# A change to a kernel

A Trainium2 kernel in Tile for eight cores. Each change is traced through the code before it is run; then its result is given, and at the end why.

## The inputs

From the reference program:

~~~python
D_MODEL = 2048
BATCH = 1
SEQ = 256
DEPTH = 1
CHUNK = 64
EPS = 1e-6
SSM_D_INNER = 2048
SSM_HEAD_DIM = 64
SSM_HEADS = SSM_D_INNER // SSM_HEAD_DIM
SSM_GROUPS = 4
SSM_HEADS_PER_GROUP = SSM_HEADS // SSM_GROUPS
SSM_STATE = 128
SSM_CONV = 4
SSD_CHUNK = 64
SSM_CONV_DIM = SSM_D_INNER + 2 * SSM_GROUPS * SSM_STATE
ATTN_HEADS = 16
ATTN_HEAD_DIM = 128
ATTN_D = ATTN_HEADS * ATTN_HEAD_DIM
IDX_HEADS = 16
IDX_HEAD_DIM = 64
TOPK_MAX = 256
ATTN_SCALE = ATTN_HEAD_DIM ** -0.5
IDX_SCALE = (IDX_HEAD_DIM ** -0.5) * (IDX_HEADS ** -0.5)
N_BRANCHES = 2
IN_SPLITS = (
    SSM_D_INNER,
    SSM_CONV_DIM,
    SSM_HEADS,
    ATTN_D,
    ATTN_D,
    ATTN_D,
    ATTN_D,
    IDX_HEADS * IDX_HEAD_DIM,
    IDX_HEAD_DIM,
    IDX_HEADS,
    N_BRANCHES * D_MODEL,
)
D_IN = sum(IN_SPLITS)
BRANCH_IN = SSM_D_INNER + ATTN_D
kernel_name = "hybrid_ssd_dsa_gated_block"
_drawn_inputs = setup_float32
def setup_float32(seed: int = 0) -> dict:
    key = jax.random.key(0)
    ks = jax.random.split(key, 14)
    f32 = jnp.float32
    x = jax.random.normal(ks[0], (BATCH, SEQ, D_MODEL), f32)
    w_in = jax.random.normal(ks[1], (DEPTH, D_MODEL, D_IN), f32) * D_MODEL ** -0.5
    conv_w = jax.random.normal(ks[2], (DEPTH, SSM_CONV, SSM_CONV_DIM), f32) * SSM_CONV ** -0.5
    conv_b = jax.random.normal(ks[3], (DEPTH, SSM_CONV_DIM), f32) * 0.02
    dt0 = jnp.exp(jax.random.uniform(ks[4], (DEPTH, SSM_HEADS), f32, np.log(1e-3), np.log(1e-1)))
    dt_bias = dt0 + jnp.log(-jnp.expm1(-dt0))
    a_log = jnp.log(jax.random.uniform(ks[5], (DEPTH, SSM_HEADS), f32, 1.0, 16.0))
    d_skip = 1.0 + 0.1 * jax.random.normal(ks[6], (DEPTH, SSM_HEADS), f32)
    gn_m = 1.0 + 0.02 * jax.random.normal(ks[7], (DEPTH, SSM_D_INNER), f32)
    gate_bias = 0.02 * jax.random.normal(ks[8], (DEPTH, N_BRANCHES * D_MODEL), f32)
    w_branch = jax.random.normal(ks[9], (DEPTH, BRANCH_IN, D_MODEL), f32) * (BRANCH_IN // N_BRANCHES) ** -0.5
    w_out = jax.random.normal(ks[10], (DEPTH, D_MODEL, D_MODEL), f32) * D_MODEL ** -0.5
    norm_in = 1.0 + 0.02 * jax.random.normal(ks[11], (DEPTH, D_MODEL), f32)
    norm_final = 1.0 + 0.02 * jax.random.normal(ks[12], (D_MODEL,), f32)
    return {"x": x, "w_in": w_in, "conv_w": conv_w, "conv_b": conv_b, "dt_bias": dt_bias,
            "a_log": a_log, "d_skip": d_skip, "gn_m": gn_m, "gate_bias": gate_bias,
            "w_branch": w_branch, "w_out": w_out, "norm_in": norm_in, "norm_final": norm_final}
def setup_float32(seed=0):
    import zlib
    import numpy as np
    out = dict(_drawn_inputs(seed))
    spreads = {}
    factors = {'conv_b': 13.696,
     'gn_m': 85.09,
     'gate_bias': 8.0,
     'norm_in': 3.484,
     'norm_final': 24.634,
     'd_skip': 49.142}
    for name, (base, spread) in spreads.items():
        noise = np.random.default_rng([zlib.crc32(name.encode()), seed]).standard_normal(out[name].shape)
        drawn = base * np.exp(spread * noise) if base else spread * noise
        out[name] = __import__('jax').numpy.asarray(drawn.astype(out[name].dtype))
    for name, factor in factors.items():
        out[name] = (out[name] * factor).astype(out[name].dtype)
    return out
def setup_inputs():
    return {k: jnp.asarray(v).astype(jnp.bfloat16) for k, v in setup_float32(0).items()}
~~~

## The kernel

This version passes the check below. Parts that the changes do not touch are left out, as marked.

~~~python
from contextlib import ExitStack
import numpy as np
import ml_dtypes
from concourse import mybir, bass
from concourse.masks import make_identity
BF = mybir.dt.bfloat16
F32 = mybir.dt.float32
ALU = mybir.AluOpType
ACT = mybir.ActivationFunctionType
AX = mybir.AxisListType
GROUPS = [list(range(8))]
NEG = -1e30
ATTN_SCALE = 128 ** -0.5
SHARD = ("core_a", "core_b", "hbm")
C_Z, C_X, C_B, C_C, C_DT = 0, 2048, 4096, 4608, 5120
C_Q, C_K, C_V, C_GA = 5152, 7200, 9248, 11296
C_QI, C_KI, C_GM, C_GB = 13344, 14368, 14448, 16496
def input_shard_spec():
    return {
        "x": (None, None, SHARD),
        "norm_in": (None, SHARD),
        "w_branch": (None, None, SHARD),
        "w_out": (None, None, SHARD),
        "gn_m": (None, SHARD),
        "dt_bias": (None, SHARD),
        "a_log": (None, SHARD),
        "d_skip": (None, SHARD),
        "norm_final": (SHARD,),
    }
# ... lines 30 to 44 left out
        hh, g = divmod(i, 2)
# ... lines 46 to 53 left out
def _visible():
    rows = []
    for r in range(8):
        for t in list(range(64 + 8 * r, 72 + 8 * r)) + list(range(128 + 16 * r, 144 + 16 * r)):
            rows.append(np.where(np.arange(256) < (t // 64 + 1) * 64, 0.0, NEG))
    return np.stack(rows).astype(ml_dtypes.bfloat16)
def kernel(tc, ins, outs):
# ... lines 61 to 63 left out
    const_d = nc.inline_tensor(const_np, name="consts")
    vis_d = nc.inline_tensor(_visible(), name="vis")
    with ExitStack() as es:
        P = es.enter_context(tc.sbuf_pool(name="sb", bufs=1))
        W = es.enter_context(tc.sbuf_pool(name="wk", bufs=2))
        W8 = es.enter_context(tc.sbuf_pool(name="w8", bufs=9))
        PS = es.enter_context(tc.psum_pool(name="ps", bufs=6))
        PT = es.enter_context(tc.psum_pool(name="pt", bufs=2))
        def ps_tile(shape):
            return PS.tile([128, 512], F32, name="mm")[: shape[0], : shape[1]]
        def tpose(out_dtype):
            t = PT.tile([128, 512], F32, name="tp")[:]
            return t.bitcast(BF) if out_dtype == BF else t
        def w8():
            return W8.tile([128, 16, 256], BF, name="w8")
        qown = P.tile([128, 8, 24], BF, name="qown")
        bcA = P.tile([128, 8, 256], BF, name="bcA")
        bias0 = P.tile([128, 128], BF, name="bias0")
        bias1 = P.tile([128, 256], BF, name="bias1")
        ssall = P.tile([128, 8, 2], F32, name="ssall")
        ymA = [P.tile([128, 8, 256], BF, name=f"ymA{j}") for j in range(2)]
        yaA = P.tile([128, 8, 512], BF, name="yaA")
        mgA = [[P.tile([128, 8, 128], BF, name=f"mgA{t}{c}") for c in range(2)] for t in range(2)]
        finA = [P.tile([128, 8, 256], BF, name=f"finA{t}") for t in range(2)]
        xTs = [P.tile([128, 8, 256], BF, name=f"xT{j}") for j in range(2)]
        ssX = P.tile([128, 9, 2], F32, name="ssX")
        ssE = [P.tile([128, 17], F32, name=f"ssE{t}") for t in range(2)]
        ssA = [s[:, 0:16].rearrange("p (r o) -> p r o", o=2) for s in ssE]
        t1 = P.tile([128, 2, 2, 128], F32, name="t1")
        wrm = t1[:].rearrange("p a b c -> p (a b c)").bitcast(BF)[:, 0:512]
        nc.vector.memset(wrm, 0.0)
        ident = P.tile([128, 128], BF, name="ident")
        make_identity(nc, ident[:])
        ident = ident[:]
# ... lines 98 to 102 left out
        kA = P.tile([64, 8, 32], F32, name="kA")
        wA = P.tile([16, 8, 24], F32, name="wA")
        dA = P.tile([128, 8, 8], F32, name="dA")
        kT = P.tile([128, 2, 256], BF, name="kTi")
        for h in range(2):
            nc.vector.memset(kT[64 - 64 * h:128 - 64 * h, h, :], 0.0)
        wMl = P.tile([128, 2, 128], BF, name="wMl")
        nc.vector.memset(wMl[:, :, 112:128], 0.0)
        shared = [*xTs, ssX, kA, wA, dA, kT, qown, bcA, bias0, bias1, ssall, *ymA, yaA, *mgA[0], *mgA[1], *finA, *ssE]
        cc = es.enter_context(tc.collective(replica_groups=GROUPS, shared_outs=[s[:] for s in shared], sems=22))
        es.enter_context(tc.manual_schedule())
        def gather(k, *pairs, **pat):
            pat = pat or {"repeat": "R p f -> S p R f"}
            inc = sum(cc.remote_dma_broadcast_einops(dst, src, remote_sem=cc.sems[k], **pat) for dst, src in pairs)
            cc.wait_inc(cc.sems[k], inc, acquire=[dst for dst, _ in pairs])
        pw = PT.tile([128, 512], F32, name="tp")
        def warm_up(n):
            for _ in range(n):
                nc.tensor.matmul(pw[:], lhsT=wrm[:, 0:128], rhs=wrm, start=True, stop=True)
        xres = P.tile([128, 2, 256], BF, name="xres")
        gcol = P.tile([128, 2], BF, name="gcol")
        cst = P.tile([128, const_np.shape[1]], BF, name="cst")
        nc.vector.memset(cst[:, off["selh"][0]:], 0.0)
        nc.scalar.dma_start(out=xres[:], in_=x[0].rearrange("(t p) d -> p t d", p=128))
        with nc.allow_non_contiguous_dma(reason="per-channel scalars"):
            nc.scalar.dma_start(out=gcol[:], in_=ins["norm_in"][0].rearrange("(k p) -> p k", p=128))
        pid = nc.sync.partition_id()
        warm = P.tile([128, 1], F32, name="warm")
        nc.scalar.activation(warm[:], t1[:, 0, 0, 0:1], ACT.Tanh)
        def C(name, rows=128):
            o, n = off[name]
            return cst[:rows, o:o + n]
        wv = w_in[0].rearrange("(k p) c -> p k c", p=128)
        queue = []
        def stream(out, in_, small=False, after=None):
            d = nc.sync.dma_start(out=out, in_=in_)
            if small:
                return
            if after is None and len(queue) >= 4:
                after = queue[-4]
            if after is not None:
                tc.add_manual_dep(d.ins, after.ins.name,
                                  mybir.DependencyInfo(mybir.DependencyClass.Sync, mybir.DependencyReason.DATA), reason="loads in flight")
            queue.append(d)
        def load_k(t, src, split):
            step = 16 // split
            for s in range(split):
                stream(t[:, s * step:(s + 1) * step, :], src[:, s * step:(s + 1) * step, :])
            return t
        def load_w(o):
            return load_k(w8(), wv[:, :, bass.ds(o, 256)], 4)
        wX, wZ = w8(), w8()
        by_parity = [slice(8 * i + j, 8 * i + j + 7, 2) for j in range(2) for i in range(2)]
        def load_part(w, o, s, after=None):
            stream(w[:, by_parity[s], :], wv[:, by_parity[s], bass.ds(pid * 256 + o, 256)], after=after)
        load_part(wX, C_X, 0)
        load_part(wX, C_X, 1)
        q = nc.gpsimd
        rows1 = P.tile([120, 128], BF, name="rows1")
        rows2 = P.tile([128, 128], BF, name="rows2")
        q.memset(rows2[:], 0.0)
        warm_up(4)
        gT = P.tile([128, 2], F32, name="gT")
        nc.vector.tensor_copy(gT[:], gcol[:])
        ssx = P.tile([128, 2], F32, name="ssx")
        junk = P.tile([128, 2, 256], BF, name="junk")
        turned = [ps_tile([128, 256]).bitcast(BF)[:, 0:256] for _ in range(2)]
        mine = [P.tile([128, 256], BF, name=f"xTm{j}") for j in range(2)]
# ... lines 171 to 184 left out
        tc.add_manual_dep(odd.ins, queue[1].ins.name,
# ... lines 186 to 190 left out
        load_part(wX, C_X, 3, odd)
        stream(wMl[:, :, 0:80], wv[:, bass.ds(pid * 2, 2), C_KI:C_KI + 80], small=True)
        stream(wMl[:, :, 80:112], wv[:, bass.ds(pid * 2, 2), C_DT:C_DT + 32], small=True)
        load_part(wZ, C_Z, 2)
        load_part(wZ, C_Z, 3)
        wQ = load_w(pid * 256 + C_Q)
        wQI = load_k(P.tile([128, 16, 128], BF, name="wQI"), wv[:, :, bass.ds(pid * 128 + C_QI, 128)], 4)
        mhalf = P.tile([128, 2], F32, name="mhalf")
        q.memset(mhalf[:], -0.5)
        def rsqrt(out, total):
            nc.gpsimd.tensor_tensor(out, total, mhalf[:, :total.shape[1]], ALU.pow)
        rss = P.tile([128, 2], F32, name="rss")
        nc.vector.tensor_reduce(rss[:], ssX[:].rearrange("p r o -> p o r"), AX.X, ALU.add)
        rsqrt(rss[:], rss[:])
        hv = P.tile([128, 10], BF, name="hv")
# ... lines 206 to 211 left out
        vis = P.tile([24, 256], BF, name="vis_sb")
        q.dma_start(out=vis[:], in_=vis_d[bass.ds(pidp * 24, 24), :])
        ones = P.tile([128, 128], BF, name="ones")
        q.memset(ones[:], 1.0)
        u = P.tile([128, 3, 260], F32, name="u")
        q.memset(u[:, :, 0:4], 0.0)
        a3 = P.tile([128, 2, 128], BF, name="a3")
        wown = P.tile([128, 24], BF, name="wown")
        selw = P.tile([128, 4, 128], BF, name="selw")
        rel = P.tile([128, 4, 256], BF, name="rel")
        for pad in (a3, wown, selw, rel):
            q.memset(pad[:], 0.0)
        low = off["selh"][0]
        stream(cst[:, 0:low], const_d[:, 0:low], small=True)
        stream(cst[0:16, low:], const_d[0:16, low:], small=True)
        wK = load_w(pid * 256 + C_K)
        wBC = load_k(P.tile([128, 16, 128], BF, name="wBC"), wv[:, :, bass.ds((pid % 2) * 512 + (pid // 2) * 128 + C_B, 128)], 4)
        wVv = load_w(pid * 256 + C_V)
        wGA = load_w(pid * 256 + C_GA)
        wG = [load_w(pid * 256 + C_GM)]
        def xT(k, t0=0, t1=256):
            return xTs[k % 2][:, k // 2, t0:t1]
        def split2(cols, n):
            parts = P.tile([128, 2, 2], BF, name=f"{n}_s")
            nc.vector.tensor_copy(parts[:, 0, :], cols)
            nc.vector.tensor_tensor(parts[:, 1, :], cols, parts[:, 0, :], ALU.subtract)
            return parts
        def spread(parts):
            ps = ps_tile([128, 256])
            for t in range(2):
                for i in range(2):
                    nc.tensor.matmul(ps[:, t * 128:(t + 1) * 128], lhsT=parts[:, i, t:t + 1].to_broadcast([128, 128]), rhs=ident,
                                     start=i == 0, stop=i == 1)
            return ps
        def proj(w, c0, m, tok0=0, mid=None):
            ps = ps_tile([m, 256 - tok0])
            mid = {8: mid} if callable(mid) else mid or {}
            for k in range(16):
                if k in mid:
                    mid[k]()
                nc.tensor.matmul(ps, lhsT=w[:, k, c0:c0 + m], rhs=xT(k, tok0), start=k == 0, stop=k == 15)
            return ps
        def half2(ps, w, parity):
            for i in range(2):
                for c in range(2):
                    for k in range(8 * i + parity, 8 * i + parity + 7, 2):
                        nc.tensor.matmul(ps[c], lhsT=w[:, k, c * 128:(c + 1) * 128], rhs=xT(k), start=k == 0, stop=k == 15)
        def proj2(w, mids=()):
            ps = [ps_tile([128, 256]) for _ in range(2)]
            for kq in range(4):
                if kq in mids:
                    mids[kq]()
                for c in range(2):
                    for k in range(4 * kq, 4 * kq + 4):
                        nc.tensor.matmul(ps[c], lhsT=w[:, k, c * 128:(c + 1) * 128], rhs=xT(k), start=k == 0, stop=k == 15)
            return ps
        def normed_half(ps):
            half = W.tile([128, 256], F32, name="half")
            nc.vector.scalar_tensor_tensor(half[:], ps, 0.5, rb[:], ALU.mult, ALU.mult)
            return half
        def tanh(a):
            th = W.tile([128, 256], F32, name="th")
            nc.scalar.activation(th[:], a, ACT.Tanh)
            return th
        def silu_of(o, th, half):
            nc.vector.scalar_tensor_tensor(o[:], th[:], 1.0, half, ALU.add, ALU.mult)
        psX = [ps_tile([128, 256]) for _ in range(2)]
        psZ = [ps_tile([128, 256]) for _ in range(2)]
# ... lines 280 to 282 left out
        cw = P.tile([128, 4, 3], F32, name="cw")
        cbias = P.tile([128, 3], F32, name="cbias")
        rb = P.tile([128, 256], F32, name="rb")
        gbias = P.tile([128, 2, 2], F32, name="gbias")
        gn = P.tile([128, 2], F32, name="gn")
        hvf = P.tile([128, 10], F32, name="hvf")
        pidv = nc.vector.partition_id()
        def params():
            ps1 = tpose(BF)
            nc.tensor.transpose(ps1[:, 0:120], rows1[:], ident[0:120, 0:120])
            cwv = ps1[:, 0:96].rearrange("p (k b) -> p k b", b=24)
            nc.vector.tensor_scalar(cw[:, :, 0:2], cwv[:, :, bass.ds(pidv * 2, 2)], 0.5, None, ALU.mult)
            bcb = (pidv % 2) * 4 + pidv // 2 + 16
            nc.vector.tensor_scalar(cw[:, :, 2:3], cwv[:, :, bass.ds(bcb, 1)], 0.5, None, ALU.mult)
            nc.vector.tensor_scalar(cbias[:, 0:2], ps1[:, bass.ds(pidv * 2 + 96, 2)], 0.5, None, ALU.mult)
            nc.vector.tensor_scalar(cbias[:, 2:3], ps1[:, bass.ds(bcb + 96, 1)], 0.5, None, ALU.mult)
        rparts = split2(rss[:], "rsd")
        def rows():
            ps = spread(rparts)
            nc.vector.tensor_copy(rb[:], ps)
            ps2 = tpose(BF)
            nc.tensor.transpose(ps2[:, 0:128], rows2[:], ident)
            nc.vector.tensor_scalar(gbias[:], ps2[:, 0:32].rearrange("p (b c) -> p b c", c=16)[:, :, bass.ds(pidv * 2, 2)], 0.5, None, ALU.mult)
            nc.vector.tensor_copy(gn[:], ps2[:, 32:34])
        dtb, dcol = hvf[:, 0:4], hvf[:, 8:10]
        acc = [P.tile([128, 256], F32, name=f"acc{i}") for i in range(3)]
        cv = [P.tile([128, 256], BF, name=f"cv{i}") for i in range(3)]
        def conv_in(i, ps):
            nc.vector.tensor_tensor(u[:, i, 4:260], ps, rb[:], ALU.mult)
            nc.scalar.activation(acc[i][:], u[:, i, 4:260], ACT.Identity, scale=cw[:, 3, i:i + 1], bias=cbias[:, i:i + 1])
        def tap_x(i, k):
            prod = W.tile([128, 256], F32, name="prod")
            nc.scalar.activation(prod[:], u[:, i, 1 + k:257 + k], ACT.Copy, scale=cw[:, k, i:i + 1])
            nc.gpsimd.tensor_tensor(acc[i][:], acc[i][:], prod[:], ALU.add)
        def tap(i, k):
            nc.vector.scalar_tensor_tensor(acc[i][:], u[:, i, 1 + k:257 + k], cw[:, k, i:i + 1], acc[i][:], ALU.mult, ALU.add)
        params()
        rows()
        half2(psX, wX, 1)
        nc.vector.tensor_copy(hvf[:], hv[:])
        psM = ps_tile([128, 512])
        for j in range(2):
            nc.tensor.matmul(psM[:, 0:256], lhsT=wMl[:, j, :], rhs=mine[j][:], start=j == 0, stop=j == 1)
# ... lines 326 to 329 left out
        kpart = P.tile([64, 256], F32, name="kpart")
        wpart = P.tile([128, 8, 24], F32, name="wpart")
        dpart = P.tile([128, 8, 2, 4], F32, name="dpart")
# ... lines 333 to 343 left out
        aneg = P.tile([128, 4], F32, name="aneg")
        nc.scalar.activation(aneg[:], hvf[:, 4:8], ACT.Exp)
        conv_in(0, psX[0])
        conv_in(1, psX[1])
        ksum = P.tile([64, 32], F32, name="ksum")
        kmine = P.tile([64, 32], BF, name="kmine")
        nc.vector.tensor_reduce(ksum[:], kA[:].rearrange("p r f -> p f r"), AX.X, ALU.add)
        nc.vector.tensor_tensor(kmine[:], ksum[:], rb[0:64, bass.ds(pidv * 32, 32)], ALU.mult)
        gather(21, *[(kT[64 * h:64 * h + 64, h, :].rearrange("p (r f) -> p r f", r=8), kmine[:]) for h in range(2)])
        dsum = P.tile([128, 2, 4], F32, name="dsum")
        nc.vector.tensor_reduce(dsum[:].rearrange("p t h -> p (t h)"), dA[:].rearrange("p r f -> p f r"), AX.X, ALU.add)
        dtx = P.tile([128, 2, 4], F32, name="dtx")
        for t in range(2):
            nc.vector.scalar_tensor_tensor(dtx[:, t, :], dsum[:, t, :], rsd[:, t:t + 1], dtb, ALU.mult, ALU.add)
        dte = P.tile([128, 2, 4], F32, name="dte")
        nc.scalar.activation(dte[:], dtx[:], ACT.Abs)
        nc.scalar.activation(dte[:], dte[:], ACT.Exp, scale=-1.0)
        for k in range(3):
            tap_x(0, k)
        wsum = P.tile([16, 24], F32, name="wsum")
        nc.vector.tensor_reduce(wsum[:], wA[:].rearrange("p r f -> p f r"), AX.X, ALU.add)
        nc.vector.tensor_tensor(wown[0:16, 0:8], wsum[:, 0:8], rb[0:16, bass.ds(pidv * 8 + 64, 8)], ALU.mult)
        nc.vector.tensor_tensor(wown[0:16, 8:24], wsum[:, 8:24], rb[0:16, bass.ds(pidv * 16 + 128, 16)], ALU.mult)
        for k in range(3):
            tap(1, k)
        hz, thz = [], []
        for j in range(2):
            hz.append(normed_half(psZ[j]))
            thz.append(tanh(hz[j][:]))
        nc.scalar.activation(dte[:], dte[:], ACT.Ln, bias=1.0)
        nc.scalar.activation(warm[:], warm[:], ACT.Exp)
        thx = [tanh(acc[i][:]) for i in range(2)]
        pida = nc.scalar.partition_id()
        def qk_drain(ps, sc, name):
            o = P.tile([128, 256], BF, name=name)
            nc.vector.scalar_tensor_tensor(o[:], ps, sc, rb[:], ALU.mult, ALU.mult)
            return o
        psQ = proj2(wQ)
        zs = [P.tile([128, 256], F32, name=f"zs{j}") for j in range(2)]
        qT = [qk_drain(psQ[j], ATTN_SCALE, f"qT{j}") for j in range(2)]
        psq = proj(wQI, 0, 128, 64)
        qall = P.tile([128, 8, 24], BF, name="qall")
        nc.vector.tensor_copy(qall[:, :, 0:8], psq[:, 0:64].rearrange("p (s f) -> p s f", f=8))
        nc.vector.tensor_copy(qall[:, :, 8:24], psq[:, 64:192].rearrange("p (s f) -> p s f", f=16))
        gather(0, (qown[:], qall[:]), rearrange="R p S f -> S p R f")
        for j in range(2):
            silu_of(zs[j], thz[j], hz[j][:])
        dt = P.tile([128, 2, 4], F32, name="dt")
        dta = P.tile([128, 2, 4], F32, name="dta")
        d3 = P.tile([128, 2, 3, 4], BF, name="d3")
        nc.vector.scalar_tensor_tensor(dt[:], dtx[:], 0.0, dte[:], ALU.max, ALU.add)
        nc.vector.scalar_tensor_tensor(dta[:], dt[:], -1.0, aneg[:].unsqueeze(1).to_broadcast([128, 2, 4]), ALU.mult, ALU.mult)
        nc.vector.tensor_copy(d3[:, :, 0, :], dta[:])
        nc.vector.tensor_tensor(dta[:], dta[:], d3[:, :, 0, :], ALU.subtract)
        nc.vector.tensor_copy(d3[:, :, 1, :], dta[:])
        nc.vector.tensor_tensor(d3[:, :, 2, :], dta[:], d3[:, :, 1, :], ALU.subtract)
        for i in range(2):
            silu_of(cv[i], thx[i], acc[i][:])
        pac = tpose(F32)
        def acum():
            part = [d3[:, t].rearrange("p a h -> p (a h)") for t in range(2)]
            nc.tensor.matmul(pac[:, 0:12], lhsT=C("tri"), rhs=part[0], start=True, stop=True)
            nc.tensor.matmul(pac[:, 12:24], lhsT=C("tri"), rhs=part[1], start=True, stop=False)
            nc.tensor.matmul(pac[:, 12:24], lhsT=ones[:], rhs=part[0], start=False, stop=True)
        prel = []
        psw_ = []
        def scores():
            psw = tpose(F32)
            psw_.append(psw)
            for i in range(4):
                nc.tensor.matmul(psw[0:96, i * 24:(i + 1) * 24], lhsT=C("er")[:, i * 96:(i + 1) * 96], rhs=wown[:], start=True, stop=True)
            for hh in range(2):
                ps = ps_tile([96, 512])
                for g in range(2):
                    nc.tensor.matmul(ps[:, g * 256:(g + 1) * 256], lhsT=qown[:, 4 * g:4 * g + 4, :].rearrange("p r t -> p (r t)"),
                                     rhs=kT[:, hh, :], start=True, stop=True)
                prel.append(ps.rearrange("p (g s) -> p g s", g=2))
        psK = proj2(wK, mids={3: acum})
        av = a3[:, :, 0:12].rearrange("p t (a h) -> p t a h", h=4)
        ac = P.tile([128, 2, 4], F32, name="ac")
        nac = P.tile([128, 2, 4], F32, name="nac")
        nc.vector.tensor_reduce(ac[:], pac[:, 0:24].rearrange("p (t a h) -> p t h a", t=2, a=3), AX.X, ALU.add)
        nc.vector.tensor_copy(av[:, :, 0, :], ac[:])
        nc.vector.tensor_scalar(nac[:], ac[:], -1.0, None, ALU.mult)
        nc.vector.tensor_tensor(ac[:], ac[:], av[:, :, 0, :], ALU.subtract)
        nc.vector.tensor_copy(av[:, :, 1, :], ac[:])
        nc.vector.tensor_tensor(av[:, :, 2, :], ac[:], av[:, :, 1, :], ALU.subtract)
        psc_ = []
        def weigh_scores():
            psc = ps_tile([128, 256])
            psc_.append(psc)
            nc.vector.tensor_tensor(selw[0:96, :, 0:24], psw_[0][0:96, 0:96].rearrange("p (i t) -> p i t", t=24),
                                    C("delta", 96).unsqueeze(1).to_broadcast([96, 4, 24]), ALU.mult)
            for hh in range(2):
                nc.scalar.activation(rel[0:96, 2 * hh:2 * hh + 2, :], prel[hh], ACT.Relu)
            for i in range(4):
                nc.tensor.matmul(psc, lhsT=selw[:, i, :], rhs=rel[:, i, :], start=i == 0, stop=i == 3)
        kkT = [qk_drain(psK[j], 1.0, f"kT{j}") for j in range(2)]
        psB = proj(wBC, 0, 128, mid={0: scores, 8: weigh_scores})
        work = [W.tile([24, 256], F32, name="work")]
        nc.vector.tensor_tensor(work[0][:], psc_[0][0:24, :], vis[:], ALU.add)
        def top8(between=None):
            m8 = W.tile([24, 8], F32, name="m8")
            nc.vector.max(m8[:], work[0][:])
            if between:
                between()
            nxt = W.tile([24, 256], F32, name="work")
            nc.vector.match_replace(nxt[:], m8[:], work[0][:], -3e38)
            work[0] = nxt
        vv = P.tile([128, 2, 256], BF, name="vv")
        def v_proj(t, mid):
            ps = ps_tile([128, 256])
            for k in range(16):
                if k in mid:
                    mid[k]()
                nc.tensor.matmul(ps, lhsT=xT(k, t * 128, (t + 1) * 128), rhs=wVv[:, k, :], start=k == 0, stop=k == 15)
            return ps
        asp = P.tile([128, 256], BF, name="asp")
        cvT = P.tile([128, 512], BF, name="cvT")
        xdt = P.tile([128, 2, 4, 64], BF, name="xdt")
        def turn():
            pas = tpose(BF)
            for t in range(2):
                nc.tensor.transpose(pas[:, t * 128:(t + 1) * 128], a3[:, t], ident)
            nc.scalar.copy(asp[:], pas[:, 0:256])
            pst = tpose(BF)
            for t in range(2):
                for j in range(2):
                    nc.tensor.transpose(pst[:, t * 256 + j * 128:t * 256 + (j + 1) * 128], cv[j][:, t * 128:(t + 1) * 128], ident)
            nc.scalar.copy(cvT[:], pst[:, 0:512])
            nc.gpsimd.tensor_tensor(xdt[:], cvT[:].rearrange("p (t h e) -> p t h e", t=2, e=64),
                                    dt[:].unsqueeze(3).to_broadcast([128, 2, 4, 64]), ALU.mult)
        def decay(h):
            pd = ps_tile([128, 384])
            sel = C("selh")[:, h * 128:(h + 1) * 128]
            nc.tensor.matmul(pd[:, 0:256], lhsT=sel, rhs=asp[:], start=True, stop=False)
            nc.tensor.matmul(pd[:, 0:128], lhsT=ident, rhs=C("negm"), start=False, stop=True)
            nc.tensor.matmul(pd[:, 256:384], lhsT=sel, rhs=asp[:, 128:256], start=True, stop=False)
            nc.tensor.matmul(pd[:, 256:384], lhsT=ident, rhs=C("negm"), start=False, stop=True)
            dec = P.tile([128, 384], F32, name=f"dec{h}")
            nc.scalar.activation(dec[:, 0:256], pd[:, 0:256], ACT.Exp, bias=nac[:, 0, h:h + 1])
            nc.scalar.activation(dec[:, 256:384], pd[:, 256:384], ACT.Exp, bias=nac[:, 1, h:h + 1])
            return dec
        dec4 = []
        def next_decay():
            dec4.append(decay(len(dec4)))
        top8()
        conv_in(2, psB)
        psV = [v_proj(0, {2: turn, 12: next_decay})]
        top8()
        for k in range(3):
            tap(2, k)
        thb = tanh(acc[2][:])
        top8()
        silu_of(cv[2], thb, acc[2][:])
        gather(1, (bcA[:], cv[2][:]))
        nc.scalar.activation(vv[:, 0, :], psV[0], ACT.Identity, scale=rsd[:, 0:1])
        psV.append(v_proj(1, {0: next_decay, 6: next_decay, 12: next_decay}))
        nc.scalar.activation(vv[:, 1, :], psV[1], ACT.Identity, scale=rsd[:, 1:2])
        BC = P.tile([128, 2, 256], BF, name="BC")
        cbs = P.tile([128, 384], F32, name="cbs")
        def cb():
            nc.scalar.copy(BC[:], bcA[:, bass.ds((pida // 2) * 2, 2), :])
            pcb = ps_tile([128, 384])
            nc.tensor.matmul(pcb[:, 0:256], lhsT=BC[:, 0, 0:128], rhs=BC[:, 1, :], start=True, stop=True)
            nc.tensor.matmul(pcb[:, 256:384], lhsT=BC[:, 0, 128:256], rhs=BC[:, 1, 128:256], start=True, stop=True)
            nc.scalar.copy(cbs[:], pcb)
        MT = []
        def weigh(dec, eng):
            m = P.tile([128, 384], BF, name=f"MT{len(MT)}")
            eng.tensor_tensor(m[:], dec[:], cbs[:], ALU.mult)
            MT.append(m)
        for _ in range(2):
            top8()
        psGA = proj(wGA, 0, 128, mid={10: cb})
        for h in range(4):
            weigh(dec4[h], nc.vector if h % 2 else nc.gpsimd)
        for _ in range(3):
            top8()
        mb = P.tile([24, 256], BF, name="mb")
        nc.vector.tensor_scalar(mb[:], work[0][:], -2e38, NEG, ALU.is_gt, ALU.mult)
        gather(2, (bias0[64:128, :], mb[0:8, 0:128]), (bias1[:], mb[8:24, :]), repeat="R p f -> S (R p) f")
        yz, sq = [], []
        def ssd_out(j):
            py = ps_tile([128, 256])
            for hh in range(2):
                h = 2 * j + hh
                o = py[hh * 64:(hh + 1) * 64, :]
                nc.tensor.matmul(o, lhsT=xdt[:, 0, h, :], rhs=MT[h][:, 0:256], start=True, stop=False)
                nc.tensor.matmul(o[:, 128:256], lhsT=xdt[:, 1, h, :], rhs=MT[h][:, 256:384], start=False, stop=True)
            y = P.tile([128, 256], F32, name=f"yz{j}")
            nc.vector.scalar_tensor_tensor(y[:], cv[j][:], dcol[:, j:j + 1], py, ALU.mult, ALU.add)
            nc.vector.tensor_tensor(y[:], y[:], zs[j][:], ALU.mult)
            yz.append(y)
            s = P.tile([128, 256], BF, name=f"sq{j}")
            nc.scalar.activation(s[:], y[:], ACT.Square)
            sq.append(s)
        sg = [P.tile([128, 256], F32, name=f"sg{h}") for h in range(2)]
        hg = normed_half(psGA)
        thg = tanh(hg[:])
        psGA = proj(wGA, 128, 128, mid={8: lambda: ssd_out(0), 14: lambda: ssd_out(1)})
        silu_of(sg[0], thg, hg[:])
        hg = normed_half(psGA)
        thg = tanh(hg[:])
        ya = P.tile([128, 512], BF, name="ya")
        ya_last = [None]
        def logits(h):
# ... lines 551 to 555 left out
            for t in range(2):
                n = 128 * (t + 1)
                nl = W.tile([128, 256], F32, name=f"nl{t}")
                nm = W.tile([128, 1], F32, name=f"nm{t}")
                nc.vector.tensor_tensor_reduce(nl[:, 0:n], pl[t], (bias0 if t == 0 else bias1)[:], -1.0, 3e38, ALU.add, ALU.min, nm[:])
                p.append(nl)
                sm.append(W.tile([128, 1], F32, name=f"sm{t}"))
                nc.scalar.activation(p[t][:, 0:n], nl[:, 0:n], ACT.Exp, bias=nm[:], scale=-1.0, accum_out=sm[t][:])
            return p, sm
        def softmax(p, sm):
            pn = []
            for t in range(2):
                n = 128 * (t + 1)
                rs = W.tile([128, 1], F32, name=f"rs{t}")
                nc.vector.reciprocal(rs[:], sm[t][:])
                pn.append(W.tile([128, 256], BF, name=f"pn{t}"))
                nc.vector.tensor_scalar(pn[t][:, 0:n], p[t][:, 0:n], rs[:], None, ALU.mult)
            return pn
        def transposed(pn):
            ptp = tpose(BF)
            for t in range(2):
                for s in range(t + 1):
                    c0 = 256 if s else t * 128
                    nc.tensor.transpose(ptp[:, c0:c0 + 128], pn[t][:, s * 128:(s + 1) * 128], ident)
            pT = W.tile([128, 384], BF, name="pT")
            nc.vector.tensor_copy(pT[:], ptp[:, 0:384])
            return pT
        def values(h, pT):
            po = ps_tile([128, 256])
            nc.tensor.matmul(po, lhsT=vv[:, 0, h * 128:(h + 1) * 128], rhs=pT[:, 0:256], start=True, stop=False)
            nc.tensor.matmul(po[:, 128:256], lhsT=vv[:, 1, h * 128:(h + 1) * 128], rhs=pT[:, 256:384], start=False, stop=True)
            ya_last[0] = nc.vector.tensor_tensor(ya[:, h * 256:(h + 1) * 256], po, sg[h][:], ALU.mult)
        tg = [P.tile([128, 2, 2, 128], F32, name=f"tg{b}") for b in range(2)]
        def gate_drain(b, c, ps):
            half = normed_half(ps)
            nc.scalar.activation(tg[b][:, :, c, :], half[:].rearrange("p (t n) -> p t n", t=2), ACT.Tanh, bias=gbias[:, b, c:c + 1])
        ssc = P.tile([128, 2], F32, name="ssc")
        def sums():
            pss = tpose(F32)
            for t in range(2):
                for j in range(2):
                    nc.tensor.matmul(pss[:, t:t + 1], lhsT=sq[j][:, t * 128:(t + 1) * 128], rhs=C("r512"), start=j == 0, stop=j == 1)
            nc.vector.tensor_copy(ssc[:], pss[:, 0:2])
            gather(3, (ssall[:], ssc[:]))
# ... lines 600 to 603 left out
        gss = P.tile([128, 2], F32, name="gss")
# ... lines 605 to 613 left out
        ym = P.tile([128, 512], BF, name="ym")
        def norm_m():
            pg = spread(gparts)
            for j in range(2):
                nc.vector.scalar_tensor_tensor(ym[:, j * 256:(j + 1) * 256], yz[j][:], gn[:, j:j + 1], pg, ALU.mult, ALU.mult)
                gather((4, 17)[j], (ymA[j][:], ym[:, j * 256:(j + 1) * 256]))
# ... lines 620 to 630 left out
        nf_bc = P.tile([128, 256], BF, name="nf_bc")
        stream(nf_bc[:], ins["norm_final"][:].partition_broadcast(128))
        tc.add_manual_dep(queue[first].ins, ya_last[0].ins.name,
# ... lines 634 to 642 left out
        for t in range(2):
            for c in range(2):
# ... lines 645 to 648 left out
                t2 = W.tile([128, 128], F32, name="t2")
                nc.vector.scalar_tensor_tensor(t2[:], tg[1][:, t, c], 1.0, pc, ALU.add, ALU.mult)
                mg = P.tile([128, 128], BF, name=f"mg{t}{c}")
                nc.vector.tensor_tensor(mg[:], t1[:, t, c], t2[:], ALU.add)
                gather(6 + 2 * t + c, (mgA[t][c][:], mg[:]))
        def final_scale(t):
            tot = W.tile([128, 1], F32, name="tot")
            nc.vector.tensor_reduce(tot[:], ssE[t][:], AX.X, ALU.add)
            rf = W.tile([128, 1], F32, name="rf")
            rsqrt(rf[:], tot[:])
            return rf
        for t in range(2):
            po = [ps_tile([128, 128]) for _ in range(2)]
            def first(h):
                for r in range(8):
                    nc.tensor.matmul(po[h], lhsT=mgA[t][0][:, r, :], rhs=wo[:, 2 * r, h * 128:(h + 1) * 128], start=r == 0, stop=False)
            first(0)
            v = W.tile([128, 256], F32, name="half")
            sq2 = W.tile([128, 256], F32, name="th")
            ssf = P.tile([128, 2], F32, name=f"ssf{t}")
            for h in range(2):
# ... lines 670 to 676 left out
                fin = P.tile([128, 128], BF, name=f"fin{t}{h}")
# ... lines 678 to 686 left out
        def scaled(t, i, eng):
            rs = slice(2 * i, 2 * i + 2)
            if eng is nc.scalar:
                eng.activation(ob[t][:, rs, :], finA[t][:, rs, :], ACT.Copy, scale=rf[t][:])
            else:
                eng.tensor_scalar(ob[t][:, rs, :], finA[t][:, rs, :], rf[t][:], None, ALU.mult)
        def store(t, i, n=1, eng=nc.sync):
            eng.dma_start(out=outs[0][0, t * 128:(t + 1) * 128, i * 512:(i + n) * 512],
                          in_=ob[t][:, 2 * i:2 * (i + n), :].rearrange("p r c -> p (r c)"))
# ... lines 696 to 706 left out
~~~

## The check

Each version is built for the chip and then run in the instruction-level simulator with its race detector on. The run must end, and the outputs must be finite and agree with the reference within bounds. A version can fail by a data race, a semaphore race, a deadlock, NaN or inf, wrong values, a read of memory that it has not written, or a refusal by the build. The simulator fills memory that was never written with NaN and refuses most reads of bytes that still belong to an earlier tile. Tile gives a tile its slot at its first write; tiles of one tag take their slots in the order in which the code first writes them, while other ready work may be reordered; a deadlock over slots is found when the kernel is built.

## Change 1, to the kernel above

~~~diff
--- before.py
+++ after.py
@@ -76,6 +76,7 @@
             return t.bitcast(BF) if out_dtype == BF else t
         def w8():
             return W8.tile([128, 16, 256], BF, name="w8")
+        qA = P.tile([128, 8, 48], F32, name="qA")
         qown = P.tile([128, 8, 24], BF, name="qown")
         bcA = P.tile([128, 8, 256], BF, name="bcA")
         bias0 = P.tile([128, 128], BF, name="bias0")
@@ -108,7 +109,7 @@
             nc.vector.memset(kT[64 - 64 * h:128 - 64 * h, h, :], 0.0)
         wMl = P.tile([128, 2, 128], BF, name="wMl")
         nc.vector.memset(wMl[:, :, 112:128], 0.0)
-        shared = [*xTs, ssX, kA, wA, dA, kT, qown, bcA, bias0, bias1, ssall, *ymA, yaA, *mgA[0], *mgA[1], *finA, *ssE]
+        shared = [*xTs, ssX, kA, wA, dA, kT, qA, bcA, bias0, bias1, ssall, *ymA, yaA, *mgA[0], *mgA[1], *finA, *ssE]
         cc = es.enter_context(tc.collective(replica_groups=GROUPS, shared_outs=[s[:] for s in shared], sems=22))
         es.enter_context(tc.manual_schedule())
         def gather(k, *pairs, **pat):
@@ -127,6 +128,7 @@
         with nc.allow_non_contiguous_dma(reason="per-channel scalars"):
             nc.scalar.dma_start(out=gcol[:], in_=ins["norm_in"][0].rearrange("(k p) -> p k", p=128))
         pid = nc.sync.partition_id()
+        pidt = nc.tensor.partition_id()
         warm = P.tile([128, 1], F32, name="warm")
         nc.scalar.activation(warm[:], t1[:, 0, 0, 0:1], ACT.Tanh)
         def C(name, rows=128):
@@ -194,7 +196,9 @@
         load_part(wZ, C_Z, 2)
         load_part(wZ, C_Z, 3)
         wQ = load_w(pid * 256 + C_Q)
-        wQI = load_k(P.tile([128, 16, 128], BF, name="wQI"), wv[:, :, bass.ds(pid * 128 + C_QI, 128)], 4)
+        wQI = P.tile([128, 8, 256], BF, name="wQI")
+        for h in range(2):
+            stream(wQI[:, 4 * h:4 * h + 4, :], wv[:, bass.ds((pid % 2) * 8 + 4 * h, 4), bass.ds((pid // 2) * 256 + C_QI, 256)])
         mhalf = P.tile([128, 2], F32, name="mhalf")
         q.memset(mhalf[:], -0.5)
         def rsqrt(out, total):
@@ -224,8 +228,8 @@
         low = off["selh"][0]
         stream(cst[:, 0:low], const_d[:, 0:low], small=True)
         stream(cst[0:16, low:], const_d[0:16, low:], small=True)
+        wBC = load_k(P.tile([128, 16, 128], BF, name="wBC"), wv[:, :, bass.ds((pid % 2) * 512 + (pid // 2) * 128 + C_B, 128)], 4)
         wK = load_w(pid * 256 + C_K)
-        wBC = load_k(P.tile([128, 16, 128], BF, name="wBC"), wv[:, :, bass.ds((pid % 2) * 512 + (pid // 2) * 128 + C_B, 128)], 4)
         wVv = load_w(pid * 256 + C_V)
         wGA = load_w(pid * 256 + C_GA)
         wG = [load_w(pid * 256 + C_GM)]
@@ -251,8 +255,10 @@
                     mid[k]()
                 nc.tensor.matmul(ps, lhsT=w[:, k, c0:c0 + m], rhs=xT(k, tok0), start=k == 0, stop=k == 15)
             return ps
-        def half2(ps, w, parity):
+        def half2(ps, w, parity, mid=None):
             for i in range(2):
+                if i and mid:
+                    mid()
                 for c in range(2):
                     for k in range(8 * i + parity, 8 * i + parity + 7, 2):
                         nc.tensor.matmul(ps[c], lhsT=w[:, k, c * 128:(c + 1) * 128], rhs=xT(k), start=k == 0, stop=k == 15)
@@ -300,6 +306,7 @@
         def rows():
             ps = spread(rparts)
             nc.vector.tensor_copy(rb[:], ps)
+        def rows_gate():
             ps2 = tpose(BF)
             nc.tensor.transpose(ps2[:, 0:128], rows2[:], ident)
             nc.vector.tensor_scalar(gbias[:], ps2[:, 0:32].rearrange("p (b c) -> p b c", c=16)[:, :, bass.ds(pidv * 2, 2)], 0.5, None, ALU.mult)
@@ -316,9 +323,8 @@
             nc.gpsimd.tensor_tensor(acc[i][:], acc[i][:], prod[:], ALU.add)
         def tap(i, k):
             nc.vector.scalar_tensor_tensor(acc[i][:], u[:, i, 1 + k:257 + k], cw[:, k, i:i + 1], acc[i][:], ALU.mult, ALU.add)
-        params()
-        rows()
-        half2(psX, wX, 1)
+        half2(psX, wX, 1, lambda: (params(), rows()))
+        rows_gate()
         nc.vector.tensor_copy(hvf[:], hv[:])
         psM = ps_tile([128, 512])
         for j in range(2):
@@ -345,6 +351,10 @@
         nc.scalar.activation(aneg[:], hvf[:, 4:8], ACT.Exp)
         conv_in(0, psX[0])
         conv_in(1, psX[1])
+        for k in range(3):
+            tap_x(0, k)
+        for k in range(3):
+            tap(1, k)
         ksum = P.tile([64, 32], F32, name="ksum")
         kmine = P.tile([64, 32], BF, name="kmine")
         nc.vector.tensor_reduce(ksum[:], kA[:].rearrange("p r f -> p f r"), AX.X, ALU.add)
@@ -358,21 +368,17 @@
         dte = P.tile([128, 2, 4], F32, name="dte")
         nc.scalar.activation(dte[:], dtx[:], ACT.Abs)
         nc.scalar.activation(dte[:], dte[:], ACT.Exp, scale=-1.0)
-        for k in range(3):
-            tap_x(0, k)
+        hz, thz = [], []
+        for j in range(2):
+            hz.append(normed_half(psZ[j]))
+            thz.append(tanh(hz[j][:]))
+        thx = [tanh(acc[i][:]) for i in range(2)]
+        nc.scalar.activation(dte[:], dte[:], ACT.Ln, bias=1.0)
+        nc.scalar.activation(warm[:], warm[:], ACT.Exp)
         wsum = P.tile([16, 24], F32, name="wsum")
         nc.vector.tensor_reduce(wsum[:], wA[:].rearrange("p r f -> p f r"), AX.X, ALU.add)
         nc.vector.tensor_tensor(wown[0:16, 0:8], wsum[:, 0:8], rb[0:16, bass.ds(pidv * 8 + 64, 8)], ALU.mult)
         nc.vector.tensor_tensor(wown[0:16, 8:24], wsum[:, 8:24], rb[0:16, bass.ds(pidv * 16 + 128, 16)], ALU.mult)
-        for k in range(3):
-            tap(1, k)
-        hz, thz = [], []
-        for j in range(2):
-            hz.append(normed_half(psZ[j]))
-            thz.append(tanh(hz[j][:]))
-        nc.scalar.activation(dte[:], dte[:], ACT.Ln, bias=1.0)
-        nc.scalar.activation(warm[:], warm[:], ACT.Exp)
-        thx = [tanh(acc[i][:]) for i in range(2)]
         pida = nc.scalar.partition_id()
         def qk_drain(ps, sc, name):
             o = P.tile([128, 256], BF, name=name)
@@ -380,14 +386,21 @@
             return o
         psQ = proj2(wQ)
         zs = [P.tile([128, 256], F32, name=f"zs{j}") for j in range(2)]
+        for i in range(2):
+            silu_of(cv[i], thx[i], acc[i][:])
         qT = [qk_drain(psQ[j], ATTN_SCALE, f"qT{j}") for j in range(2)]
-        psq = proj(wQI, 0, 128, 64)
-        qall = P.tile([128, 8, 24], BF, name="qall")
-        nc.vector.tensor_copy(qall[:, :, 0:8], psq[:, 0:64].rearrange("p (s f) -> p s f", f=8))
-        nc.vector.tensor_copy(qall[:, :, 8:24], psq[:, 64:192].rearrange("p (s f) -> p s f", f=16))
-        gather(0, (qown[:], qall[:]), rearrange="R p S f -> S p R f")
-        for j in range(2):
-            silu_of(zs[j], thz[j], hz[j][:])
+        psq = [ps_tile([128, 192]) for _ in range(2)]
+        for k4 in range(2):
+            for c in range(2):
+                for k in range(4 * k4, 4 * k4 + 4):
+                    nc.tensor.matmul(psq[c], lhsT=wQI[:, k, c * 128:(c + 1) * 128],
+                                     rhs=xTs[k % 2][:, bass.ds((pidt % 2) * 4 + k // 2, 1), 64:256].rearrange("p o t -> p (o t)"),
+                                     start=k == 0, stop=k == 7)
+        qall = P.tile([128, 8, 2, 24], F32, name="qall")
+        for c, copy in enumerate((nc.scalar.copy, nc.vector.tensor_copy)):
+            copy(qall[:, :, c, 0:8], psq[c][:, 0:64].rearrange("p (s f) -> p s f", f=8))
+            copy(qall[:, :, c, 8:24], psq[c][:, 64:192].rearrange("p (s f) -> p s f", f=16))
+        gather(0, (qA[:], qall[:].rearrange("p s c f -> p s (c f)")), rearrange="R p S f -> S p R f")
         dt = P.tile([128, 2, 4], F32, name="dt")
         dta = P.tile([128, 2, 4], F32, name="dta")
         d3 = P.tile([128, 2, 3, 4], BF, name="d3")
@@ -397,19 +410,35 @@
         nc.vector.tensor_tensor(dta[:], dta[:], d3[:, :, 0, :], ALU.subtract)
         nc.vector.tensor_copy(d3[:, :, 1, :], dta[:])
         nc.vector.tensor_tensor(d3[:, :, 2, :], dta[:], d3[:, :, 1, :], ALU.subtract)
-        for i in range(2):
-            silu_of(cv[i], thx[i], acc[i][:])
         pac = tpose(F32)
         def acum():
             part = [d3[:, t].rearrange("p a h -> p (a h)") for t in range(2)]
             nc.tensor.matmul(pac[:, 0:12], lhsT=C("tri"), rhs=part[0], start=True, stop=True)
             nc.tensor.matmul(pac[:, 12:24], lhsT=C("tri"), rhs=part[1], start=True, stop=False)
             nc.tensor.matmul(pac[:, 12:24], lhsT=ones[:], rhs=part[0], start=False, stop=True)
+        psB = proj(wBC, 0, 128, mid={12: acum})
+        av = a3[:, :, 0:12].rearrange("p t (a h) -> p t a h", h=4)
+        ac = P.tile([128, 2, 4], F32, name="ac")
+        nac = P.tile([128, 2, 4], F32, name="nac")
+        nc.vector.tensor_reduce(ac[:], pac[:, 0:24].rearrange("p (t a h) -> p t h a", t=2, a=3), AX.X, ALU.add)
+        nc.vector.tensor_copy(av[:, :, 0, :], ac[:])
+        nc.vector.tensor_scalar(nac[:], ac[:], -1.0, None, ALU.mult)
+        nc.vector.tensor_tensor(ac[:], ac[:], av[:, :, 0, :], ALU.subtract)
+        conv_in(2, psB)
+        nc.vector.tensor_copy(av[:, :, 1, :], ac[:])
+        nc.vector.tensor_tensor(av[:, :, 2, :], ac[:], av[:, :, 1, :], ALU.subtract)
+        silu_of(zs[0], thz[0], hz[0][:])
+        for k in range(3):
+            tap(2, k)
+        thb = tanh(acc[2][:])
+        qv = qA[:].rearrange("p (a two) (c f) -> p a two c f", two=2, c=2)
+        nc.vector.tensor_tensor(qown[:].rearrange("p (a c) f -> p a c f", c=2), qv[:, :, 0], qv[:, :, 1], ALU.add)
+        silu_of(cv[2], thb, acc[2][:])
+        gather(1, (bcA[:], cv[2][:]))
+        silu_of(zs[1], thz[1], hz[1][:])
         prel = []
-        psw_ = []
+        psw = tpose(F32)
         def scores():
-            psw = tpose(F32)
-            psw_.append(psw)
             for i in range(4):
                 nc.tensor.matmul(psw[0:96, i * 24:(i + 1) * 24], lhsT=C("er")[:, i * 96:(i + 1) * 96], rhs=wown[:], start=True, stop=True)
             for hh in range(2):
@@ -418,30 +447,42 @@
                     nc.tensor.matmul(ps[:, g * 256:(g + 1) * 256], lhsT=qown[:, 4 * g:4 * g + 4, :].rearrange("p r t -> p (r t)"),
                                      rhs=kT[:, hh, :], start=True, stop=True)
                 prel.append(ps.rearrange("p (g s) -> p g s", g=2))
-        psK = proj2(wK, mids={3: acum})
-        av = a3[:, :, 0:12].rearrange("p t (a h) -> p t a h", h=4)
-        ac = P.tile([128, 2, 4], F32, name="ac")
-        nac = P.tile([128, 2, 4], F32, name="nac")
-        nc.vector.tensor_reduce(ac[:], pac[:, 0:24].rearrange("p (t a h) -> p t h a", t=2, a=3), AX.X, ALU.add)
-        nc.vector.tensor_copy(av[:, :, 0, :], ac[:])
-        nc.vector.tensor_scalar(nac[:], ac[:], -1.0, None, ALU.mult)
-        nc.vector.tensor_tensor(ac[:], ac[:], av[:, :, 0, :], ALU.subtract)
-        nc.vector.tensor_copy(av[:, :, 1, :], ac[:])
-        nc.vector.tensor_tensor(av[:, :, 2, :], ac[:], av[:, :, 1, :], ALU.subtract)
-        psc_ = []
+        asp = P.tile([128, 256], BF, name="asp")
+        cvT = P.tile([128, 512], BF, name="cvT")
+        xdt = P.tile([128, 2, 4, 64], BF, name="xdt")
+        def turn_a():
+            pas = tpose(BF)
+            for t in range(2):
+                nc.tensor.transpose(pas[:, t * 128:(t + 1) * 128], a3[:, t], ident)
+            nc.scalar.copy(asp[:], pas[:, 0:256])
+        def turn_x():
+            pst = tpose(BF)
+            for t in range(2):
+                for j in range(2):
+                    nc.tensor.transpose(pst[:, t * 256 + j * 128:t * 256 + (j + 1) * 128], cv[j][:, t * 128:(t + 1) * 128], ident)
+            nc.scalar.copy(cvT[:], pst[:, 0:512])
+            nc.gpsimd.tensor_tensor(xdt[:], cvT[:].rearrange("p (t h e) -> p t h e", t=2, e=64),
+                                    dt[:].unsqueeze(3).to_broadcast([128, 2, 4, 64]), ALU.mult)
+        psK = proj2(wK, mids={2: turn_a, 3: scores})
+        nc.vector.tensor_tensor(selw[0:96, :, 0:24], psw[0:96, 0:96].rearrange("p (i t) -> p i t", t=24),
+                                C("delta", 96).unsqueeze(1).to_broadcast([96, 4, 24]), ALU.mult)
+        for hh in range(2):
+            nc.scalar.activation(rel[0:96, 2 * hh:2 * hh + 2, :], prel[hh], ACT.Relu)
+        kkT = [qk_drain(psK[j], 1.0, f"kT{j}") for j in range(2)]
+        vv = P.tile([128, 2, 256], BF, name="vv")
+        def v_proj(t, mid):
+            ps = ps_tile([128, 256])
+            for k in range(16):
+                if k in mid:
+                    mid[k]()
+                nc.tensor.matmul(ps, lhsT=xT(k, t * 128, (t + 1) * 128), rhs=wVv[:, k, :], start=k == 0, stop=k == 15)
+            return ps
+        work = [W.tile([24, 256], F32, name="work")]
         def weigh_scores():
             psc = ps_tile([128, 256])
-            psc_.append(psc)
-            nc.vector.tensor_tensor(selw[0:96, :, 0:24], psw_[0][0:96, 0:96].rearrange("p (i t) -> p i t", t=24),
-                                    C("delta", 96).unsqueeze(1).to_broadcast([96, 4, 24]), ALU.mult)
-            for hh in range(2):
-                nc.scalar.activation(rel[0:96, 2 * hh:2 * hh + 2, :], prel[hh], ACT.Relu)
             for i in range(4):
                 nc.tensor.matmul(psc, lhsT=selw[:, i, :], rhs=rel[:, i, :], start=i == 0, stop=i == 3)
-        kkT = [qk_drain(psK[j], 1.0, f"kT{j}") for j in range(2)]
-        psB = proj(wBC, 0, 128, mid={0: scores, 8: weigh_scores})
-        work = [W.tile([24, 256], F32, name="work")]
-        nc.vector.tensor_tensor(work[0][:], psc_[0][0:24, :], vis[:], ALU.add)
+            nc.vector.tensor_tensor(work[0][:], psc[0:24, :], vis[:], ALU.add)
         def top8(between=None):
             m8 = W.tile([24, 8], F32, name="m8")
             nc.vector.max(m8[:], work[0][:])
@@ -450,29 +491,6 @@
             nxt = W.tile([24, 256], F32, name="work")
             nc.vector.match_replace(nxt[:], m8[:], work[0][:], -3e38)
             work[0] = nxt
-        vv = P.tile([128, 2, 256], BF, name="vv")
-        def v_proj(t, mid):
-            ps = ps_tile([128, 256])
-            for k in range(16):
-                if k in mid:
-                    mid[k]()
-                nc.tensor.matmul(ps, lhsT=xT(k, t * 128, (t + 1) * 128), rhs=wVv[:, k, :], start=k == 0, stop=k == 15)
-            return ps
-        asp = P.tile([128, 256], BF, name="asp")
-        cvT = P.tile([128, 512], BF, name="cvT")
-        xdt = P.tile([128, 2, 4, 64], BF, name="xdt")
-        def turn():
-            pas = tpose(BF)
-            for t in range(2):
-                nc.tensor.transpose(pas[:, t * 128:(t + 1) * 128], a3[:, t], ident)
-            nc.scalar.copy(asp[:], pas[:, 0:256])
-            pst = tpose(BF)
-            for t in range(2):
-                for j in range(2):
-                    nc.tensor.transpose(pst[:, t * 256 + j * 128:t * 256 + (j + 1) * 128], cv[j][:, t * 128:(t + 1) * 128], ident)
-            nc.scalar.copy(cvT[:], pst[:, 0:512])
-            nc.gpsimd.tensor_tensor(xdt[:], cvT[:].rearrange("p (t h e) -> p t h e", t=2, e=64),
-                                    dt[:].unsqueeze(3).to_broadcast([128, 2, 4, 64]), ALU.mult)
         def decay(h):
             pd = ps_tile([128, 384])
             sel = C("selh")[:, h * 128:(h + 1) * 128]
@@ -487,16 +505,9 @@
         dec4 = []
         def next_decay():
             dec4.append(decay(len(dec4)))
-        top8()
-        conv_in(2, psB)
-        psV = [v_proj(0, {2: turn, 12: next_decay})]
-        top8()
-        for k in range(3):
-            tap(2, k)
-        thb = tanh(acc[2][:])
-        top8()
-        silu_of(cv[2], thb, acc[2][:])
-        gather(1, (bcA[:], cv[2][:]))
+        psV = [v_proj(0, {2: weigh_scores, 6: next_decay, 11: turn_x})]
+        for _ in range(2):
+            top8()
         nc.scalar.activation(vv[:, 0, :], psV[0], ACT.Identity, scale=rsd[:, 0:1])
         psV.append(v_proj(1, {0: next_decay, 6: next_decay, 12: next_decay}))
         nc.scalar.activation(vv[:, 1, :], psV[1], ACT.Identity, scale=rsd[:, 1:2])
@@ -513,9 +524,9 @@
             m = P.tile([128, 384], BF, name=f"MT{len(MT)}")
             eng.tensor_tensor(m[:], dec[:], cbs[:], ALU.mult)
             MT.append(m)
-        for _ in range(2):
+        psGA = proj(wGA, 0, 128, mid={4: cb})
+        for _ in range(3):
             top8()
-        psGA = proj(wGA, 0, 128, mid={10: cb})
         for h in range(4):
             weigh(dec4[h], nc.vector if h % 2 else nc.gpsimd)
         for _ in range(3):
@@ -541,7 +552,7 @@
         sg = [P.tile([128, 256], F32, name=f"sg{h}") for h in range(2)]
         hg = normed_half(psGA)
         thg = tanh(hg[:])
-        psGA = proj(wGA, 128, 128, mid={8: lambda: ssd_out(0), 14: lambda: ssd_out(1)})
+        psGA = proj(wGA, 128, 128, mid={4: lambda: ssd_out(0), 10: lambda: ssd_out(1)})
         silu_of(sg[0], thg, hg[:])
         hg = normed_half(psGA)
         thg = tanh(hg[:])
~~~

### Trace

1. The diff in order.
 - `qA` [128,8,48] F32 is new and replaces `qown` in `shared`; `pidt` is new on the tensor engine.
 - `wQI` becomes [128,8,256], half the K rows and twice the columns. `wBC` streams before `wK`.
 - `half2` gains `mid`. `rows` is split, with `rows_gate` taking a second "tp" tile.
 - The taps of channels 0 and 1 move up. `hz`/`thz`/`thx` are built together, before Ln.
 - `silu_of(cv[i])` moves ahead of the `qT` drains. The index projection uses two "mm" banks. `qall` is F32 [128,8,2,24], and gather 0 targets `qA`.
 - `psB`, `acum` and `conv_in(2)` move before `psK`. `silu_of(zs[0])` and `silu_of(zs[1])` move behind `conv_in(2)` and gather 1. `qown` is now formed by an add.
 - `turn` is split, `scores`/`weigh_scores` move, and the `top8`, `cb` and `ssd_out` positions change.

2. Index projection: do the K halves match? Take core 5: pid%2=1, pid//2=2. `wQI` holds global k 8..15 and columns 512..767 of QI. For local k=0 the moving operand is `xTs[0][:, 4]`, which is global k=8. For k=3 it is `xTs[1][:, 5]`, k=11. For k=7 it is `xTs[1][:, 7]`, k=15. Both operands agree, and start at k=0 and stop at k=7 bracket each group in its own bank. For core 0 the same formula gives k 0..7.

3. Does the sum restore the old `qown`? Senders 2a and 2a+1 hold the two K halves of columns 256a..256a+255. `qv[:, :, 0]` and `qv[:, :, 1]` are those senders, and c selects the 128-column block. The result at row 2a+c covers columns (2a+c)*128, as before. The flattened pair is 2*24=48 elements, equal to `qA`'s last dimension. Token parts 0:8 and 8:24 keep 64 and 128 tokens over 8 receivers. The output is written by the vector add before `scores` reads it, and both its inputs are in SBUF. This closes.

4. Gather 0: are the remote writes ordered with the read? `gather` passes `dst` as acquire, and `dst` is `qA[:]`, which is now in `shared`. The new read of `qA` follows the wait in the code. `qall` has all four slices written: `nc.scalar.copy` fills c=0 and the vector copy c=1, from different PSUM banks. Those two copies may overlap, but they share neither a bank nor bytes. Semaphore 0 is still used by one gather.

5. `half2` with `mid`: `params` and `rows` write a "tp" and an "mm" tile between the psX matmuls. The Trainium skill's PSUM page says a start flag clears bits only in its own bank and the quadrants written, so the psX groups keep theirs. `conv_in(0)` comes after both writers of `cw`, `cbias` and `rb`. `gbias` and `gn` are written by `rows_gate`, long before `gate_drain` and `norm_m`.

6. PSUM tag "tp", 2 slots: `psw = tpose(F32)` is called before `turn_a`, but its slot comes at its first write. The order of first writes is pac, pas, psw, pst. pac is released by the vector reduce before `psK`, and pas by the scalar copy to `asp`, so psw finds a slot. No tile there waits on a later reader.

7. PSUM tag "mm", 6 slots. During `psK` the live tiles are psK 2 and prel 2. In `v_proj(0)` there are psV, psc and one pd, with prel drained by the Relus issued earlier. `psB` is drained by `conv_in(2)`. At most 4 or 5 are live, so this closes.

8. SBUF growth is 1536 bytes for `qA` and 1152 for `qall`, while `wQI` stays at 4096. The growth is small and the total cannot be formed, since lines are left out.

9. Pool tag "th" of `W`, with bufs=2. First writes in order are thz0, thz1, thx0, thx1, thb. thz0 takes slot 0 and thz1 slot 1. thx0 then needs one of the two slots back. The readers of thz0 are only `silu_of(zs[0], thz[0], hz[0][:])`, and of thz1 only `silu_of(zs[1], thz[1], hz[1][:])`. Question: can those run before anything that needs thx0?

10. In the version before, the vector order was silu zs0, silu zs1, ..., silu cv0, silu cv1. The scalar engine could stall at thx0 until the vector engine reached silu zs0. The vector work before that point (the `qT` drains and the `qall` copies) needed only PE results, so the stall ended.

11. In the new code the vector order is: silu cv0 (reads thx0), silu cv1, the `qT` drains, the `qall` copy, the dt chain, `conv_in(2)`, then silu zs0, and silu zs1 after gather 1. Silu cv0 waits for the Tanh that writes thx0. That Tanh waits for slot 0, held by thz0. thz0 is released only by silu zs0, which sits behind silu cv0 on the vector queue. The Trainium skill's PSUM page states that the scalar and vector queues are strict FIFO, so the chip cannot step over silu cv0.

12. Could the builder hoist silu zs0? Its operands `thz[0]` and `hz[0]` are ready, so a free reordering would lift it ahead of silu cv0 and dissolve the cycle. The kernel enters `tc.manual_schedule()` before all this, and places work by hand at matmul positions, which points to kept per-engine order. With that order the cycle is certain on every run. The "half" tag holds only hz0 and hz1 here, so it adds no cycle of its own.

13. Remaining places. `silu_of(zs[0])` still precedes `ssd_out`, which reads `zs`. `cvT` and `xdt` are written in `turn_x`, before `ssd_out`. The `top8` count is 2+3+3=8, against 3+2+3=8 before. `cb` at k=4 reads `bcA` after gather 1. `wK` and `wVv` keep their "w8" order, since `wBC` is not in that tag.

14. Weighing: the index split, the gather and the PSUM slots all close. The one open fault is the cycle over the two "th" slots: scalar Tanh thx0, vector silu cv0, vector silu zs0. It stands unless ready vector work is reordered despite the manual schedule. The forecast is a deadlock over slots, found at build.

Verdict before the run: it deadlocks (chance of passing: 24 in 100).

### Result

The version deadlocked.

~~~text
concourse.bass_interp.DeadlockException: Deadlock detected!
Tile th_455 (needed by I-456, InstActivation from kernel.py::280) is waiting for a slot of tag 'th' (without tag= or offset=, a tile's tag is its name) of pool 'wk' (bufs=2); all of that tag's slots are held by th_449, th_453.
If the tiles on a line above must be live at the same time, raise bufs= for their tag or give some of them another tag.
Core 0, ins I-458, InstActivation from kernel.py::280 deadlocked waiting for instruction I-456, InstActivation from kernel.py::280 to start in instruction I-458
Core 0, ins I-459, InstActivation from kernel.py::376 deadlocked waiting for instruction I-458, InstActivation from kernel.py::280 to start in instruction I-459
Core 0, ins I-460, InstActivation from kernel.py::377 deadlocked waiting for instruction I-459, InstActivation from kernel.py::376 to start in instruction I-460
Core 0, ins I-466, InstTensorLoad from kernel.py::382 deadlocked waiting for instruction I-460, InstActivation from kernel.py::377 to start in instruction I-466
Core 0, ins I-503, InstTensorScalarPtr from kernel.py::283 deadlocked waiting for instruction I-456, InstActivation from kernel.py::280 to complete in instruction I-503
Core 0, ins I-504, InstTensorScalarPtr from kernel.py::283 deadlocked waiting for instruction I-458, InstActivation from kernel.py::280 to complete in instruction I-504
Core 0, ins I-504, InstTensorScalarPtr from kernel.py::283 deadlocked waiting for instruction I-503, InstTensorScalarPtr from kernel.py::283 to start in instruction I-504
Core 0, ins I-506, InstTensorScalarPtr from kernel.py::385 deadlocked waiting for instruction I-504, InstTensorScalarPtr from kernel.py::283 to start in instruction I-506
Core 0, ins I-508, InstTensorScalarPtr from kernel.py::385 deadlocked waiting for instruction I-506, InstTensorScalarPtr from kernel.py::385 to start in instruction I-508
Core 0, ins I-528, InstTensorCopy from kernel.py::401 d
~~~

## Trying a fix

Steps 9 to 11 found this fault. `th_449` and `th_453` are the Tanh tiles of `hz`. `th_455`, which I-456 at line 280 needs, is the first of `thx`. I-503 at line 283 is `silu_of(cv[0], ...)`, queued ahead of both `zs` silus that free the slots. The message is cut.

~~~diff
--- before.py
+++ after.py
@@ -369,8 +369,9 @@
         nc.scalar.activation(dte[:], dtx[:], ACT.Abs)
         nc.scalar.activation(dte[:], dte[:], ACT.Exp, scale=-1.0)
-        hz, thz = [], []
+        hz = []
+        zs = [P.tile([128, 256], F32, name=f"zs{j}") for j in range(2)]
         for j in range(2):
             hz.append(normed_half(psZ[j]))
-            thz.append(tanh(hz[j][:]))
+            nc.scalar.activation(zs[j][:], hz[j][:], ACT.Tanh)
         thx = [tanh(acc[i][:]) for i in range(2)]
         nc.scalar.activation(dte[:], dte[:], ACT.Ln, bias=1.0)
@@ -386,5 +387,4 @@
             return o
         psQ = proj2(wQ)
-        zs = [P.tile([128, 256], F32, name=f"zs{j}") for j in range(2)]
         for i in range(2):
             silu_of(cv[i], thx[i], acc[i][:])
@@ -428,5 +428,5 @@
         nc.vector.tensor_copy(av[:, :, 1, :], ac[:])
         nc.vector.tensor_tensor(av[:, :, 2, :], ac[:], av[:, :, 1, :], ALU.subtract)
-        silu_of(zs[0], thz[0], hz[0][:])
+        silu_of(zs[0], zs[0], hz[0][:])
         for k in range(3):
             tap(2, k)
@@ -436,5 +436,5 @@
         silu_of(cv[2], thb, acc[2][:])
         gather(1, (bcA[:], cv[2][:]))
-        silu_of(zs[1], thz[1], hz[1][:])
+        silu_of(zs[1], zs[1], hz[1][:])
         prel = []
         psw = tpose(F32)
~~~

The Tanh of `hz` goes into `zs`, which the silu then rewrites elementwise in place, so only `thx` holds the two "th" slots until the silus of `cv`, and `thb` follows them. No buffer is added and the late silus keep their places. The "half" tag gets no third tile before they run. The risk is a second fault that the deadlock hid: the new `qA` gather, the indexed `xTs` read, or a PSUM slot near left-out lines. Chance of passing: 85 in 100.

The patched version passed the check.

The patch cures the fault: `zs` takes the Tanh of `hz`, so the "th" slots are free for `thx`. The moved silus, the new gather and the early `psB` all stay, no buffer grows and no engine order is added. The run confirms this in the simulator and shows no second fault there; the patched version was not run on a chip.

## Why change 1 failed

The rule can be read from the message: tiles of one tag share the `bufs` slots of their pool, and a tile waits until one is released.

The kernel before the change also asked for these four "th" tiles in the same order. Its `zs` calls stood before the `cv` calls on the vector engine, so each slot came free before a vector instruction needed the tile that waited for it.

On a chip. The build stops while the instructions are being ordered, so no program exists and nothing reaches a chip.

The trace in hindsight. Steps 9 to 11 decided it.

Step 11 is incomplete in "That Tanh waits for slot 0, held by thz0". The Tanh can take whichever slot comes free first, as the message says that all of the tag's slots are held. The cycle closes because silu zs1, which frees the other slot, also stands behind silu cv0. Step 12 guessed that `tc.manual_schedule()` keeps the order. The result agrees.

Step 10's "needed only PE results" is false: `qk_drain` also reads `rb[:]`, which the vector engine wrote earlier. The conclusion stands.

The pass of the patched version supports the closings on the index split, gather 0 and the PSUM slots in the simulator.

To carry over. When a change moves readers of tiles that share a tag, list the tag's first writes and, for each one beyond `bufs`, check that at least one tile holding a slot can be released without waiting, on the same engine or through another, for an instruction that uses the new tile. Do this for every such tile, not just the first.
